# A change to a kernel

A Trainium2 kernel in Tile. Each change is traced through the code before it is run; then its result is given, and at the end why.

## The inputs

From the reference program:

~~~python
D_MODEL = 1024
BATCH = 1
SEQ = 256
DEPTH = 2
F32 = jnp.float32
CTX_LEN = 256
GRID_W = 64
HEAD_DIM = 64
GROUP_WIDTH = D_MODEL // 4
BLOCK = 128
NORM_EPS = 1e-6
ROPE_BASE = 10000.0
SWA_HEADS = GROUP_WIDTH // HEAD_DIM
SWA_KV_HEADS = SWA_HEADS // 2
WINDOW = 128
RET_HEADS = GROUP_WIDTH // HEAD_DIM
RET_CHUNK = 128
DIFF_HEADS = GROUP_WIDTH // HEAD_DIM
DIFF_DIM = HEAD_DIM // 2
LRU_WIDTH = GROUP_WIDTH
LRU_BLOCKS = 4
LRU_BLOCK = LRU_WIDTH // LRU_BLOCKS
CONV_WIDTH = 4
LRU_C = 8.0
D_FF = 2816
N_EXPERTS = 8
TOP_K = 2
D_FF_EXPERT = 3584
PROJ_WIDTHS = (
    SWA_HEADS * HEAD_DIM, SWA_KV_HEADS * HEAD_DIM, SWA_KV_HEADS * HEAD_DIM,
    RET_HEADS * HEAD_DIM, RET_HEADS * HEAD_DIM, RET_HEADS * HEAD_DIM, RET_HEADS * HEAD_DIM,
    DIFF_HEADS * 2 * DIFF_DIM, DIFF_HEADS * 2 * DIFF_DIM, DIFF_HEADS * HEAD_DIM,
    LRU_WIDTH, LRU_WIDTH)
D_IN = sum(PROJ_WIDTHS)
kernel_name = 'hybrid_parallel_heads_dit_block'
~~~

The reference program's inputs, by name, type and shape:

~~~text
x: float32 [1, 256, 1024]
c: float32 [1, 1024]
ctx: float32 [1, 256, 1024]
c_ctx: float32 [1024]
w_ada: float32 [2, 1024, 6144]
b_ada: float32 [2, 6144]
g_norm1: float32 [2, 1024]
g_norm2: float32 [2, 1024]
w_in: float32 [2, 1024, 2816]
w_out: float32 [2, 1024, 1024]
attn_sink: float32 [2, 4]
ret_decay_logit: float32 [2, 2, 4]
ret_gn: float32 [2, 256]
diff_lambda: float32 [2, 4, 32]
diff_gn: float32 [2, 256]
conv_w: float32 [2, 4, 256]
conv_b: float32 [2, 256]
lru_wa: float32 [2, 2, 4, 64, 64]
lru_ba: float32 [2, 2, 256]
lru_wx: float32 [2, 2, 4, 64, 64]
lru_bx: float32 [2, 2, 256]
lru_lambda: float32 [2, 2, 256]
ffn_w1: float32 [1, 1024, 2816]
ffn_w3: float32 [1, 1024, 2816]
ffn_w2: float32 [1, 2816, 1024]
moe_router: float32 [1, 1024, 8]
moe_w1: float32 [1, 8, 1024, 3584]
moe_w3: float32 [1, 8, 1024, 3584]
moe_w2: float32 [1, 8, 3584, 1024]
final_norm: float32 [1024]
~~~

## The kernel

This version passes the check below. Parts that the changes do not touch are left out, as marked.

~~~python
import math
from contextlib import ExitStack, nullcontext
import numpy as np
import concourse.bass as bass
import concourse.tile as tile
from concourse import mybir
F32 = mybir.dt.float32
F32R = mybir.dt.float32r
I32 = mybir.dt.int32
U32 = mybir.dt.uint32
AF = mybir.ActivationFunctionType
ALU = mybir.AluOpType
AX = mybir.AxisListType
PSUM = bass.MemoryType.PSUM
P = 128
D = 1024
KT = D // P
NL = 256
NT = 512
HD = 64
WINDOW = 128
EPS = 1e-6
FF = 2816
NF = FF // P
HF = NF // 2
NE = 8
# ... lines 27 to 35 stand in the diff
NEG = -1e30
GELU_C = math.sqrt(2.0 / math.pi)
_LC = {}
_off = 0
for _l in range(2):
    for _n, _w in (("b_ada", 48), ("g1", 8), ("g2", 8), ("retgn", 2), ("diffgn", 2), ("convw", 8),
                   ("convb", 2), ("ba", 4), ("bx", 4), ("lam", 4), ("sink", 4), ("dec", 8), ("dl", 128)):
        _LC[_l, _n] = (_off, _w)
        _off += _w
for _n, _w in (("final", 8), ("c", 16), ("eps", 1)):
    _LC[0, _n] = (_off, _w)
    _off += _w
NCST = _off
_TA = {n: i * P for i, n in enumerate(("ident", "ones", "half", "r64", "r32"))}
# ... lines 50 to 56 stand in the diff
class Net:
    def __init__(self, ctx, tc, I, out):
        self.ctx, self.tc, self.nc, self.I, self.out = ctx, tc, tc.nc, I, out
        nc = self.nc
        self.uid = 0
        self.const = ctx.enter_context(tc.tile_pool(name="const", bufs=1))
        self.cst = self.const.tile([P, NCST], F32, name="cst")
        self.tab = self.const.tile([P, NTA], F32, name="tab")
        self.X = self.const.tile([P, KT, NT], F32, name="X")
        self.mod = [self.const.tile([P, 48, 2], F32, name=f"mod{l}") for l in range(2)]
        self.amp = [[self.const.tile([P, KT, 2], F32, name=f"amp{l}{i}") for i in range(2)] for l in range(2)]
        self.sc = self.const.tile([P, KT, 32], F32, name="sc")
        nc.sync.dma_start(self.cst, I["cst"])
        nc.sync.dma_start(self.tab, I["tab"])
        for h in range(2):
            nc.sync.dma_start(self.X[:, 4 * h:4 * h + 4], I["xT"][:, 4 * h:4 * h + 4])
        self.nr = [0, 0]
# ... lines 74 to 80 stand in the diff
    def nm(self, s):
        self.uid += 1
        return f"{s}_{self.uid}"
    def c(self, name, l=0, i=None, n=1):
        o, w = _LC[l, name]
        return self.cst[:, o:o + w] if i is None else self.cst[:, o + i:o + i + n]
    def t(self, name, n=P):
        if name in _TR:
            return self.tabr[:, _TR[name]:_TR[name] + n]
        return self.tab[:, _TA[name]:_TA[name] + n]
    def stile(self, tag, dt, base, i):
        n = self.nr[i]
        self.nr[i] += 1
        more = self.extra[1 + i] if self.extra else 0
        own = n % (base + more) >= base
        pool, bufs, t = (self.extra[0], more, tag + "x") if own else (self.stream, base, tag)
        return pool, dict(tag=t, bufs=bufs)
    def dq(self):
# ... lines 99 to 106 stand in the diff
        pool, kw = self.stile("w", F32R, 3, 1)
        return pool.tile([P, 2048], F32R, name=self.nm(name), **kw)
    def split(self, t, n=2048, step=1024):
        if self.wide:
            hi, lo = self.wtile("whi"), self.wtile("wlo")
# ... lines 112 to 121 stand in the diff
            m = min(step, n - c)
            w = self.wtile("w")
            hi, lo = w[:, :1024], w[:, 1024:]
            self.nc.scalar.activation(hi[:, :m], t[:, c:c + m], AF.Copy)
            self.nc.vector.tensor_sub(lo[:, :m], t[:, c:c + m], hi[:, :m].bitcast(F32))
            out.append((hi, lo))
        return out
    def weights(self, src, n=2048, step=1024):
        return self.split(self.raw(src, n), n, step)
    def to_parts(self, hi, lo, src):
        self.nc.scalar.activation(hi, src, AF.Copy)
        return self.nc.vector.tensor_sub(lo, src, hi.bitcast(F32))
    def mm3(self, out, lhi, llo, rhi, rlo, first, last):
        mm = self.nc.tensor.matmul
        mm(out, llo, rhi, start=first, stop=False)
# ... lines 137 to 148 left out
    def ada(self, l, g, scratch):
        nc = self.nc
        st = {}
        def step(k):
            if k == 0:
                st["ps"] = self.ps.tile([P, 512], F32, tag="ada", name=self.nm("ada"), bufs=1)
            w = self.raw(self.I["ada"][l, g, k])
# ... lines 156 to 176 left out
    def ada_first(self, b, scratch):
        nc = self.nc
        ps = self.ps.tile([P, 512], F32, tag="ada", name=self.nm("ada"), bufs=1)
        for h in range(2):
            w = self.raw(self.I["ada0"][b, h])
# ... lines 182 to 190 left out
        nc.vector.reduce_sum(r, pt.rearrange("p (c j r) -> p c r j", j=4, r=32)[:, :, 0:2], AX.X)
# ... lines 192 to 198 left out
    def tick(self, n=1):
        for _ in range(n):
            if self.bg:
                self.bg.pop(0)()
    def mcol(self, l, i, k, s):
        return self.mod[l][:, i * 8 + k, s:s + 1]
    def squares(self, k, n, pool):
        nc = self.nc
        sq = pool("nsq" if k else "nacc")
        nc.scalar.activation(sq[:, :n], self.X[:, k, :n], AF.Square)
# ... lines 209 to 236 left out
    def modulate(self, l, i, n, hhi, hlo, r, k, tmp):
        nc = self.nc
        y = tmp()
        for s in range(n // NL):
            c = slice(s * NL, (s + 1) * NL)
            a, b = self.amp[l][i][:, k, s:s + 1], self.mcol(l, 3 * i, k, s)
            nc.vector.scalar_tensor_tensor(y[:, c], self.X[:, k, c], a, r[:, c], ALU.mult, ALU.mult)
            nc.scalar.activation(hhi[:, k, c], y[:, c], AF.Identity, bias=b)
            nc.vector.scalar_tensor_tensor(hlo[:, k, c], y[:, c], b, hhi[:, k, c].bitcast(F32), ALU.add, ALU.subtract)
    def mixers(self, l, r=None):
        nc, tc, I = self.nc, self.tc, self.I
        full = l == 0
        nq = NT if full else NL
        with ExitStack() as cx:
            mp = cx.enter_context(tc.tile_pool(name=f"mix{l}", bufs=1))
# ... lines 252 to 256 left out
            mk = {"o": lambda: mp.tile([P, KT, NT], F32, tag="o", name=self.nm("o")),
                  "V": lambda: mp.tile([P, 4, 640], F32, tag="V", name=self.nm("V"))}
            mk["o"]()
            mk["V"]()
            self.T("first", "qk")
            steps = [self.vproj(l, ch, hhi, hlo) for ch in range(2)]
            if not full:
                next(steps[0])
# ... lines 265 to 274 left out
            for b in range(4):
                if l == 0 and b < 3:
                    self.ada_first(b + 1, self.T)
                if b == 0 and full:
                    next(steps[0])
                for k in (2 * b, 2 * b + 1):
                    self.modulate(l, 0, NT, hhi, hlo, r, k, lambda: self.T("y", "qk"))
                if b == 3:
                    if not full:
                        self.tick()
                    o, V = mk["o"](), mk["V"]()
                    steps[0].send(V)
                else:
                    next(steps[0])
            nc.scalar.activation(bd[:, 0, :1], hlo[:, KT - 1, :1].bitcast(F32), AF.Copy)
            nc.scalar.activation(self.tm[:, :1], hlo[:, KT - 1, :1].bitcast(F32), AF.Copy)
            nc.sync.dma_start(bd, I["lrubd"][l])
            nc.sync.dma_start(self.tm, I["tabm"])
            for _ in range(4):
                next(steps[1])
            steps[1].send(V)
            cols = self.small(l)
            def proj(w, i, n):
                hi, lo = w[i]
                ps = self.ps.tile([P, 512], F32, tag="mm", name=self.nm("pp"))
                for k in range(KT):
                    s = slice(k * P, (k + 1) * P)
                    self.mm3(ps[:, :n], hi[:, s], lo[:, s], hhi[:, k, :n], hlo[:, k, :n], k == 0, k == KT - 1)
                return ps
            def pair(j, n):
                w = self.weights(I["win"][l, j])
                self.tick(TICKS[l][0][j])
                return [proj(w, i, n) for i in range(2)]
            lx = [self.lru_in(l, j, ps) for j, ps in enumerate(pair(0, NT))]
# ... lines 309 to 319 left out
            w = self.weights(I["wink"][l], 1024)
# ... lines 321 to 325 left out
            for k in range(KT):
                self.to_parts(ohi[:, k, :nq], olo[:, k, :nq], o[:, k, :nq])
            for j in range(4):
                w = self.weights(I["wout"][l, j])
                for i in range(2):
                    m = 2 * j + i
                    hi, lo = w[i]
                    ps = self.ps.tile([P, 512], F32, tag="mm", name=self.nm("po"))
                    for k in range(KT):
                        s = slice(k * P, (k + 1) * P)
                        self.mm3(ps[:, :nq], hi[:, s], lo[:, s], ohi[:, k, :nq], olo[:, k, :nq], k == 0, k == KT - 1)
# ... lines 337 to 342 left out
    def vproj(self, l, ch, hhi, hlo):
# ... lines 344 to 346 left out
        for k0 in range(0, KT, 2):
            if k0 % 4 == 0:
                w = self.weights(self.I["winv"][l, ch, k0 // 4], 1280, 640)
            V = yield
            hi, lo = w[k0 // 2 % 2]
            for tt in range(4):
                ts = slice(tt * P, (tt + 1) * P)
                for k in (k0, k0 + 1):
                    ws = slice((k - k0) * 320, (k - k0 + 1) * 320)
                    mm(pv[tt][:, :320], hhi[:, k, ts], lo[:, ws], start=k == 0, stop=False)
                    mm(pv[tt][:, :320], hhi[:, k, ts], hi[:, ws], start=False, stop=False)
                    mm(pv[tt][:, :320], hlo[:, k, ts], hi[:, ws], start=False, stop=k == KT - 1)
# ... lines 359 to 361 left out
    def residual(self, l, i, m, ps, n):
        for s in range(n // NL):
            sl = slice(s * NL, (s + 1) * NL)
            self.nc.vector.scalar_tensor_tensor(self.X[:, m, sl], ps[:, sl], self.mcol(l, i, m, s),
                                                self.X[:, m, sl], ALU.mult, ALU.add)
    SLOTS = dict(qk=10, a=8, p=5, pt=3, n=3, hn=2)
# ... lines 368 to 389 left out
    def small(self, l):
# ... lines 391 to 411 left out
        nc.vector.reduce_sum(lam[:, 0:2], dl2, AX.X)
# ... lines 413 to 523 left out
    def transpose_p(self, ps, nk):
        nc = self.nc
        out = []
        for i0 in range(0, nk, 2):
            pt = self.ps.tile([P, 512], F32, tag="tp", name=self.nm("ptp"))
            for hd, p in enumerate(ps):
# ... lines 530 to 536 left out
    def blocks(self, full):
        return [(0, 0, 4), (P, 0, 4)] + ([(2 * P, NL, 2), (3 * P, NL, 2)] if full else [])
    def pv(self, po, q0, k0, nk, pts, V, vcols):
        for i in range(nk):
            for hd, vcol in enumerate(vcols):
# ... lines 542 to 544 left out
    def diff(self, l, q, k, V, cols, o, full):
        nc = self.nc
        n = NT if full else NL
        for j in range(2):
            po = self.ps.tile([P, 512], F32, tag="acc", name=self.nm("do"), bufs=1)
            for q0, k0, nk in self.blocks(full):
                w = nk * P
                pw = []
                for h in (2 * j, 2 * j + 1):
                    pm = []
                    mx = self.S("mx", 8, 6)
                    for m in range(2):
# ... lines 557 to 560 left out
                        nc.vector.reduce_max(mx[:, m:m + 1], ps[:, :w], AX.X, negate=True)
# ... lines 562 to 578 left out
    def swa(self, l, q, k, V, cols, o, full):
# ... lines 580 to 582 left out
        for j in range(2):
            po = self.ps.tile([P, 512], F32, tag="acc", name=self.nm("ao"), bufs=1)
            r = j * HD
            for bi, (q0, k0, nk) in enumerate(self.blocks(full)):
                w = nk * P
                pw = []
                for h in (2 * j, 2 * j + 1):
# ... lines 590 to 597 left out
                    nc.vector.reduce_max(mx[:, 0:1], ps[:, :w], AX.X)
# ... lines 599 to 609 left out
    def retention(self, l, q, k, g, V, cols, o, full):
# ... lines 611 to 613 left out
        for i in range(3):
            t = self.T("dist")[:, :384]
            nc.sync.dma_start(t, self.I["dist"][:, i])
            dist.append(t)
        for j in range(2):
            po = self.ps.tile([P, 512], F32, tag="acc", name=self.nm("ro"), bufs=1)
            for h in (2 * j, 2 * j + 1):
# ... lines 621 to 623 left out
                for qs, keys in [(0, ((0, 0), (1, 0), (2, 1), (3, 1)))] + ([(NL, ((2, 0), (3, 0)))] if full else []):
                    for i, (kt, tb) in enumerate(keys):
# ... lines 626 to 641 left out
    def ffn(self, l):
        nc, I = self.nc, self.I
        with self.tc.tile_pool(name="ffn", bufs=1) as fp:
            hhi = self.hp.tile([P, KT, NT], F32R, tag="hhi", name="fhhi")
            hlo = self.hp.tile([P, KT, NT], F32R, tag="hlo", name="fhlo")
            self.extra = (fp, 2, 2)
# ... lines 648 to 655 left out
            for hf in range(2):
# ... lines 657 to 659 left out
                while f < HF:
                    nf = 2 if f == 0 else 1
                    w = [self.weights(I["ffn13"][hf * HF + f + i]) for i in range(nf)]
                    pss = [[self.ps.tile([P, 512], F32, tag=t, name=self.nm("pf")) for t in ("mm", "sc")] for _ in range(nf)]
# ... lines 664 to 666 left out
                    for i, q, k in todo:
                        hi, lo = w[i][q]
                        s = slice(k * P, (k + 1) * P)
                        self.mm3(pss[i][q], hi[:, s], lo[:, s], hhi[:, k, :], hlo[:, k, :], k == 0, k == KT - 1)
                    for i in range(nf):
# ... lines 672 to 674 left out
                        self.to_parts(uhi[:, f + i, :], ulo[:, f + i, :], u)
                    f += nf
                    self.tick()
                for m in range(KT):
                    w = self.weights(I["ffn2"][hf, m], HF * P)
                    ps = self.ps.tile([P, 512], F32, tag=("mm", "sc")[m % 2], name=self.nm("pf2"))
                    for f in range(HF):
                        hi, lo = w[f // 8]
                        s = slice(f % 8 * P, (f % 8 + 1) * P)
                        self.mm3(ps, hi[:, s], lo[:, s], uhi[:, f, :], ulo[:, f, :], f == 0, f == HF - 1)
# ... lines 685 to 689 left out
    def route_start(self, l):
        nc, rp = self.nc, self.rp
        st = self.rt = {}
        mk = st["mk"] = lambda name, shape, dt=F32: rp.tile(shape, dt, name=name)
        st["tab"] = mk("tabs", [P, NTS])
        st["rw"] = mk("rw", [P, KT, NE])
        nc.sync.dma_start(st["tab"], self.I["tabs"])
        nc.sync.dma_start(st["rw"], self.I["router"])
        bias = mk("rbias", [P, NE])
        def step(half):
# ... lines 700 to 706 left out
            for tt in range(2):
                nc.scalar.activation(self.X[:, 4 * half:4 * half + 4, NL + tt * P:NL + (tt + 1) * P],
                                     pt.rearrange("p (k c) -> p k c", k=4), AF.Copy)
            pb = self.ps.tile([P, 512], F32, tag="ada", name=self.nm("shr"), bufs=1)
            for i in range(4):
                nc.tensor.matmul(pb[:, :NE], sh[:, i * P:(i + 1) * P], st["rw"][:, 4 * half + i], start=i == 0, stop=i == 3)
            if half == 0:
                nc.vector.tensor_copy(bias, pb[:, :NE])
            else:
                nc.vector.tensor_add(bias, bias, pb[:, :NE])
        st["bias"] = bias
        return [lambda: step(0), lambda: step(1)]
    def route_step(self, l, m):
        nc, st = self.nc, self.rt
        x = self.X[:, m, :NL]
        if m == 0:
            st["lg"] = [self.ps.tile([P, 512], F32, tag="tp", name=self.nm("lgt")) for _ in range(2)]
# ... lines 724 to 734 left out
        for tt in range(2):
            zz = z[:, tt * P:(tt + 1) * P]
            nc.tensor.matmul(st["lg"][tt][:, :NE], zz, st["rw"][:, m], start=m == 0, stop=m == KT - 1)
            nc.tensor.transpose(st["zt"][2 * tt + m // 4][:, m % 4 * P:(m % 4 + 1) * P], zz, self.t("ident"))
    def route(self, l):
        nc, st = self.nc, self.rt
        mk = st["mk"]
        tab = st["tab"]
        upper, io8 = tab[:, :P], tab[:, P:P + 8]
# ... lines 744 to 746 left out
        rs = st["rs"] = mk("rrs", [P, 2])
        nc.scalar.activation(rs, ps[:, :2], AF.Sqrt, bias=self.c("eps"), scale=1.0 / D)
        nc.vector.reciprocal(rs, rs)
        M = mk("M", [P, 2, NE])
        gate = mk("gate", [P, 2, NE])
        T2 = range(2)
        lg, mx, fx, w, oh = ([mk(f"{n}{tt}", sh) for tt in T2] for n, sh in (
            ("lgt", [P, NE]), ("mx", [P, 8]), ("fx", [P, 8]), ("w", [P, 4]), ("oh", [P, 2, NE])))
        ix = [mk(f"ix{tt}", [P, 8], U32) for tt in T2]
        for tt in T2:
            nc.vector.scalar_tensor_tensor(lg[tt], st["lg"][tt][:, :NE], rs[:, tt:tt + 1], st["bias"], ALU.mult, ALU.add)
# ... lines 758 to 760 left out
            nc.vector.tensor_scalar(oh[tt][:, 1], io8, fx[tt][:, 1:2], None, ALU.is_equal)
            nc.vector.scalar_tensor_tensor(M[:, tt], io8, fx[tt][:, 0:1], oh[tt][:, 1], ALU.is_equal, ALU.add)
# ... lines 763 to 766 left out
        pm = mk("pm", [P, 2, NE])
        nc.vector.tensor_scalar(pm, M, -4096.0, 4096.0, ALU.mult, ALU.add)
        self.rows(0, M[:, :, 0])
        nc.vector.tensor_add(pm, pm, ps[:, 0:16].rearrange("p (t e) -> p t e", t=2))
        nc.vector.tensor_add(pm[:, 1], pm[:, 1], ps[:, 16:24])
        tot = mk("tot", [P, 2, NE])
        nc.vector.tensor_copy(tot.rearrange("p t e -> p (t e)"), ps[:, 16:32])
        st["top"], st["fx"] = (mx, oh, w), fx
        st["lists"] = tot, pm, gate
        self.spos, self.sgate = ([[v[:, tt, 0:1]] for tt in T2] for v in (pm, gate))
    def rows(self, half, after):
        nc, st = self.nc, self.rt
        late = st["mk"](f"late{half}", [P, 2])
        nc.vector.scalar_tensor_tensor(late, after, 0.0, st["rs"], ALU.mult, ALU.add)
        for tt in range(2):
            xs = self.X[:, 4 * half:4 * half + 4, NL + tt * P:NL + (tt + 1) * P]
            zt = st["zt"][2 * tt + half].rearrange("p (k c) -> p k c", k=4)
            ins = nc.vector.scalar_tensor_tensor(xs, zt, late[:, tt:tt + 1], xs, ALU.mult, ALU.add)
        return ins
    def gates(self):
        nc, st = self.nc, self.rt
        T2 = range(2)
        mx, oh, w = st["top"]
        gate = st["lists"][2]
        for tt in T2:
            nc.vector.tensor_sub(w[tt][:, 0:1], mx[tt][:, 1:2], mx[tt][:, 0:1])
            nc.scalar.activation(w[tt][:, 1:2], w[tt][:, 0:1], AF.Exp)
            nc.vector.tensor_scalar(w[tt][:, 2:3], w[tt][:, 1:2], 1.0, None, ALU.add)
            nc.vector.reciprocal(w[tt][:, 2:3], w[tt][:, 2:3])
            nc.vector.tensor_mul(w[tt][:, 3:4], w[tt][:, 1:2], w[tt][:, 2:3])
            nc.vector.tensor_scalar(oh[tt][:, 0], st["tab"][:, P:P + 8], st["fx"][tt][:, 0:1], w[tt][:, 2:3],
                                    ALU.is_equal, ALU.mult)
            nc.vector.scalar_tensor_tensor(gate[:, tt], oh[tt][:, 1], w[tt][:, 3:4], oh[tt][:, 0], ALU.mult, ALU.add)
# ... lines 800 to 806 stand in the diff
        ln = mk("len", [P, NE])
        nc.vector.tensor_add(ln, tot[:, 0], tot[:, 1])
        nc.vector.tensor_add(key, key, ln)
        kf = key.unsqueeze(1).to_broadcast([P, NE, NE])
        ke = key.unsqueeze(2).to_broadcast([P, NE, NE])
        nc.vector.tensor_tensor(cmp, kf, ke, ALU.is_gt)
        nc.vector.reduce_sum(rank, cmp, AX.X)
        perm = mk("perm", [P, NE, NE])
        nc.vector.tensor_tensor(perm, rank.unsqueeze(1).to_broadcast([P, NE, NE]),
                                io8.unsqueeze(2).to_broadcast([P, NE, NE]), ALU.is_equal)
        def by_slot(name, v):
            tmp = mk(name + "_t", [P, NE, NE])
            nc.vector.tensor_mul(tmp, perm, v.unsqueeze(1).to_broadcast([P, NE, NE]))
            r = mk(name, [P, NE])
            nc.vector.reduce_sum(r, tmp, AX.X)
# ... lines 822 to 834 stand in the diff
                at[tt] += [r[:, q:q + 1] for q in range(1, NE)]
    def places(self, s, base, width):
        nc, mo = self.nc, self.mo
        G = mo.tile([P, 2, P], F32, tag="G", name=self.nm("G"), bufs=2)
        sp = mo.tile([P, 4], F32, tag="spb" if s == 1 else "sp", name=self.nm("spb"),
                     bufs=2 if s == 1 else 3)
        for tt in range(2):
            at = self.spos[tt][s]
            if base:
                nc.vector.tensor_scalar(sp[:, tt:tt + 1], at, float(-base), None, ALU.add)
# ... lines 845 to 854 stand in the diff
        else:
            xs = [mo.tile([P, KT, P], F32R, tag=f"x{i}{big}{width if big else ''}", name=self.nm("xg"),
# ... lines 857 to 863 stand in the diff
                for tt in range(2):
                    nc.tensor.matmul(px[:, k * width:(k + 1) * width], self.X[:, kk, NL + tt * P:NL + (tt + 1) * P],
                                     G[:, tt, :width], start=tt == 0, stop=tt == 1)
            v = px.rearrange("p (k c) -> p k c", k=nk)
            sl = slice(part * nk, (part + 1) * nk)
# ... lines 869 to 882 stand in the diff
        for tt in range(2):
            nc.tensor.matmul(pt[:, NL:NL + 1], G[:, tt], self.sgate[tt][s], start=tt == 0, stop=tt == 1)
        self.acopy(GT, pt[:, :NL])
        nc.vector.tensor_copy(sp[:, 2:3], pt[:, NL:NL + 1])
        return xs, GT, sp[:, 2:3]
    def combine(self, l, n, y, GT, gc, last=False):
        nc, mo = self.nc, self.mo
        yh = mo.tile([P, 512], F32R, tag="yh", name=self.nm("yh"), bufs=2)
        yl = mo.tile([P, 512], F32R, tag="yl", name=self.nm("yl"), bufs=2)
        nc.scalar.activation(yh, y, AF.Copy, scale=gc)
        nc.vector.scalar_tensor_tensor(yl, y, gc, yh.bitcast(F32), ALU.mult, ALU.subtract)
        for m2 in range(2):
            pool, tag = (self.hpp, "h") if last else (self.aux, "x")
# ... lines 896 to 903 left out
    def combine_pair(self, l, y, GT, gc, last=False):
        nc, mo = self.nc, self.mo
        yh = mo.tile([P, 512], F32R, tag="yh", name=self.nm("yh"), bufs=2)
        yl = mo.tile([P, 512], F32R, tag="yl", name=self.nm("yl"), bufs=2)
        nc.scalar.activation(yh, y, AF.Copy, scale=gc)
        nc.vector.scalar_tensor_tensor(yl, y, gc, yh.bitcast(F32), ALU.mult, ALU.subtract)
        for n in range(2):
            r = slice(n * 64, (n + 1) * 64)
            for m2 in range(2):
                pool, tag = (self.hpp, "h") if last else (self.aux, "x")
                pc = pool.tile([P, 512], F32, tag=tag, name=self.nm("pc"))
                for i in range(2):
                    ms = slice((2 * m2 + i) * P, (2 * m2 + i + 1) * P)
                    o = pc[:, i * NL:(i + 1) * NL]
                    nc.tensor.matmul(o, yl[r, ms], GT[r], start=True, stop=False)
# ... lines 919 to 927 stand in the diff
                   start=kh + kk == 0, stop=kh == 1 and kk == 3)
    def hidden_pair(self, a):
        nc, mo = self.nc, self.mo
        pt = self.hpp.tile([P, 512], F32, tag="h", name=self.nm("ht"))
        for i in range(4):
            nc.tensor.transpose(pt[:, i * P:(i + 1) * P], a[:, i * P:(i + 1) * P], self.t("ident"))
        v = pt.rearrange("p (f w c) -> p f w c", f=4, w=2)
        h = mo.tile([P, 4, 64], F32, tag="hn", name=self.nm("hn"), bufs=2)
        nc.scalar.activation(h, v[:, :, 0], AF.Silu)
        nc.vector.tensor_mul(h, h, v[:, :, 1])
# ... lines 938 to 944 stand in the diff
                   start=j == 0 and f == 0, stop=j == NCH - 1 and f == 3)
    def up(self, expert, j, wi, kh, blocks, pss):
# ... lines 947 to 953 stand in the diff
            for x, i, kk in todo:
                mm(ps, xs[x][:, 4 * kh + kk], ws[kk // 2][i][:, kk % 2 * 512:(kk % 2 + 1) * 512],
                   start=kh == 0 and (x, i, kk) == todo[0], stop=kh == 1 and (x, i, kk) == todo[-1])
    def hidden(self, acts):
        nc, mo = self.nc, self.mo
        parts = []
        for a in acts:
            pt = self.hpp.tile([P, 512], F32, tag="h", name=self.nm("ht"))
            hh = mo.tile([P, 4, P], F32R, tag="hh", name=self.nm("hh"), bufs=2)
            if len(a) == 1:
                for i in range(4):
                    nc.tensor.transpose(pt[:, i * P:(i + 1) * P], a[0][:, i * P:(i + 1) * P], self.t("ident"))
                hl = mo.tile([P, 4, P], F32R, tag="hl", name=self.nm("hl"), bufs=2)
                self.to_parts(hh, hl, pt.rearrange("p (f c) -> p f c", f=4))
                parts.append((hh, hl))
            else:
# ... lines 970 to 973 left out
                m = mo.tile([P, 256], F32, tag="nm", name=self.nm("nm"), bufs=1)
                nc.scalar.activation(m, pt[:, :256], AF.Silu)
                nc.vector.tensor_mul(m, m, pt[:, 256:])
                self.to_parts(hh[:, :, :64], hh[:, :, 64:], m.rearrange("p (f c) -> p f c", f=4))
                parts.append((hh,))
# ... lines 979 to 985 stand in the diff
            todo.sort(key=lambda t: (t[2], t[0], -t[1]))
            for x, i, f in todo:
                mm(yn, hs[x][:, f], ws[f // 2][i][:, f % 2 * 512:(f % 2 + 1) * 512],
# ... lines 989 to 1004 stand in the diff
            return s, j, self.hidden_pair(acts) if paired(caps[s]) else self.hidden(acts)
        def finish(todo, n):
            s, j, parts = todo
            st = state[s]
            if paired(caps[s]):
                if n:
                    return
                if j == 0:
                    st["y"] = self.ytile()
                self.down_pair(order[s], j, parts, st["y"])
                if j == NCH - 1:
                    self.combine_pair(l, st["y"], *st["blocks"][0][1:], last=s == steps[-1][0])
                return
            if len(st["blocks"]) == 1:
                if j == n == 0:
                    st["y"] = [self.ytile() for _ in range(2)]
                self.down(order[s], j, n, parts, lambda b: st["y"][n], j == 0, j == NCH - 1)
                if j == NCH - 1:
                    self.combine(l, n, st["y"][n], *st["blocks"][0][1:], last=s == steps[-1][0])
                return
            ys = []
            def temp(b):
                ys.append(self.ytile())
                return ys[b]
            if j == n == 0:
                st["acc"] = [mo.tile([P, D], F32, tag="yacc", name=self.nm("yacc"), bufs=2) for _ in parts]
            self.down(order[s], j, n, parts, temp, True, True)
            for acc, y, b in zip(st["acc"], ys, st["blocks"]):
                c = acc[:, n * 512:(n + 1) * 512]
                if j == 0:
                    nc.vector.tensor_copy(c, y)
                else:
                    nc.vector.tensor_add(c, c, y)
                if j == NCH - 1:
                    self.combine(l, n, c, *b[1:])
        for i, (s, j) in enumerate(steps):
            start(s)
            blocks = state[s]["blocks"]
# ... lines 1043 to 1045 left out
            end = i == len(steps) - 1
            if paired(caps[s]):
                ps = self.hpp.tile([P, 512], F32, tag="h", name=self.nm("ph"))
                x = blocks[0][0][0]
                self.up_pair(order[s], j, 0, x, ps)
                if todo and not end:
                    finish(todo, 0)
                self.up_pair(order[s], j, 1, x, ps)
                a = mo.tile([P, 512], F32, tag="act", name=self.nm("act"), bufs=4)
                self.acopy(a, ps)
                if todo:
                    if end:
                        finish(todo, 0)
                    finish(todo, 1)
                todo = (s, j, a)
                if i + 3 < len(steps):
                    start(steps[i + 3][0])
                continue
            pss = []
            for kh in range(2):
                self.up(order[s], j, 0, kh, blocks, pss)
            for ps, b in zip(pss, blocks):
                a = mo.tile([P, 512], F32, tag="act", name=self.nm("act"), bufs=4)
# ... lines 1069 to 1071 left out
            self.up(order[s], j, 1, 0, blocks, pss)
            if todo and not end:
                finish(todo, 0)
            self.up(order[s], j, 1, 1, blocks, pss)
            for a, ps, b in zip(acts, pss, blocks):
                if len(b[0]) > 1:
                    nc.vector.tensor_mul(a[0], a[0], ps)
                else:
                    a.append(mo.tile([P, 512], F32, tag="act", name=self.nm("act"), bufs=4))
                    nc.vector.tensor_copy(a[1], ps)
            if todo:
                if end:
                    finish(todo, 0)
                finish(todo, 1)
            todo = (s, j, acts)
# ... lines 1087 to 1128 stand in the diff
                n = nc.values_load(self.ci[0:1, s:s + 1], min_val=0, max_val=NL)
                with tc.If(n > 0):
                    self.slots(l, [(s, j) for j in range(NCH)], order, ((P,),) * NE, OVER[s])
            self.finish()
    def finish(self):
        nc, mo = self.nc, self.mo
        mk = lambda name: mo.tile([P, 2, NL], F32, tag="act", name=self.nm(name), bufs=4)
        pc = self.ytile()
        for k in range(0, KT, 2):
            sq = mk("fq")
            nc.scalar.activation(sq, self.X[:, k:k + 2, :NL], AF.Square)
            if k == 0:
                d = self.const.tile([P, 8], F32, tag="rs", name=self.nm("rs"), bufs=2)
                nc.scalar.activation(d[:, :1], sq[:, 0, :1], AF.Sqrt)
            for i in range(2):
                nc.tensor.matmul(pc[:, :NL], self.t("ones"), sq[:, i], start=k + i == 0, stop=k + i == KT - 1)
        r = mk("fr")[:, 0]
        nc.scalar.activation(r, pc[:, :NL], AF.Sqrt, bias=self.c("eps"), scale=1.0 / D)
        nc.vector.reciprocal(r, r)
        for k in range(0, KT, 2):
            o = mk("fo")
            for i in range(2):
                nc.vector.scalar_tensor_tensor(o[:, i], self.X[:, k + i, :NL], self.c("final", 0, k + i), r,
                                               ALU.mult, ALU.mult)
            nc.sync.dma_start(self.out[:, k:k + 2], o)
def backbone(ctx, tc, I, out, stop=None, dump=None):
    net = Net(ctx, tc, I, out)
    net.rp = ctx.enter_context(tc.tile_pool(name="route", bufs=1))
    net.stream = ctx.enter_context(tc.tile_pool(name="stream", bufs=2))
    p = ExitStack()
    net.ps = p.enter_context(tc.tile_pool(name="psg", bufs=2, space=PSUM))
    with tc.tile_pool(name="hp", bufs=1) as net.hp:
        net.silu_c()
        net.mixers(0)
        if stop == 0:
            tc.nc.sync.dma_start(dump, net.X)
# ... lines 1165 to 1167 left out
        net.extra = None
        if stop == 1:
            tc.nc.sync.dma_start(dump, net.X)
# ... lines 1171 to 1173 left out
        if stop == 2:
            tc.nc.sync.dma_start(dump, net.X)
# ... lines 1176 to 1181 left out
def _constants():
    f = np.float32
    i = np.arange(P)
    tab = np.zeros((P, NTA), f)
    tr = np.zeros((P, NTR), f)
    ts = np.zeros((P, NTS), f)
    tab[:, _TA["ident"]:][:, :P] = np.eye(P)
    tab[:, _TA["ones"]:][:, :P] = 1.0
    tab[:, _TA["half"]:][:, :2] = (i[:, None] // HD) == np.arange(2)[None, :]
    ts[:, :P] = i[:, None] < i[None, :]
    tr[:, _TR["iota"]:][:, :P] = i[None, :]
    for name, d in (("r64", 64), ("r32", 32)):
        r = np.zeros((P, P), f)
        for o in range(P):
            if o % d < d // 2:
                r[o + d // 2, o] = -1.0
            else:
                r[o - d // 2, o] = 1.0
        tab[:, _TA[name]:][:, :P] = r
    tr[:, _TR["iota64"]:][:, :P] = i[None, :] % 64
# ... lines 1202 to 1208 stand in the diff
    def put(name, ang, rep):
        tm[:, _TM["cos" + name]:][:, :NL] = np.tile(np.cos(ang).astype(f).T, (rep, 1))
        tm[:, _TM["sin" + name]:][:, :NL] = np.tile(np.sin(ang).astype(f).T, (rep, 1))
    def axial(dim):
        row = np.repeat(np.arange(NL // 64, dtype=f), 64)
        col = np.tile(np.arange(64, dtype=f), NL // 64)
# ... lines 1215 to 1224 left out
    return tab, tr, ts, tm, dist
def layout(inputs):
# ... lines 1227 to 1253 left out
    r["tab"], r["tabr"], r["tabs"], r["tabm"], r["dist"] = _constants()
# ... lines 1255 to 1272 left out
    for g, name in enumerate(("lru_wa", "lru_wx")):
# ... lines 1274 to 1284 left out
    r["router"] = np.ascontiguousarray(a["moe_router"][0].reshape(KT, P, NE).transpose(1, 0, 2))
    moe = np.empty((NE, NCH, 6, P, 2048), f)
    for i, name in enumerate(("moe_w1", "moe_w3")):
        m = a[name][0].reshape(NE, 2, 4, P, NCH, 512).transpose(0, 4, 1, 3, 2, 5)
        moe[:, :, 2 * i:2 * i + 2] = m.reshape(NE, NCH, 2, P, 2048)
    m = a["moe_w2"][0].reshape(NE, NCH, 4, P, 2, 512).transpose(0, 1, 4, 3, 2, 5)
    moe[:, :, 4:6] = m.reshape(NE, NCH, 2, P, 2048)
    r["moe"] = moe
    return r
def kernel(**inputs):
# ... lines 1295 to 1297 left out
    arrays, I = {}, {}
    for name, v in layout(inputs).items():
        arrays[f"in_{name}"] = v
        I[name] = nc.dram_tensor(f"in_{name}", v.shape, mybir.dt.from_np(v.dtype), kind="ExternalInput").ap()
    out = nc.dram_tensor("out_0", (P, KT, NL), F32, kind="ExternalOutput").ap()
    with tile.TileContext(nc) as tc, ExitStack() as ctx:
        backbone(ctx, tc, I, out)
# ... lines 1305 to 1307 left out
~~~

## The check

Each version is built for the chip and then run in the instruction-level simulator with its race detector on. The run must end, and the outputs must be finite and agree with the reference within bounds. A version can fail by a data race, a semaphore race, a deadlock, NaN or inf, wrong values, a read of memory that it has not written, or a refusal by the build. The simulator fills memory that was never written with NaN and refuses most reads of bytes that still belong to an earlier tile. Tile gives a tile its slot at its first write; tiles of one tag take their slots in the order in which the code first writes them, while other ready work may be reordered; a deadlock over slots is found when the kernel is built.

## Change 1, to the kernel above

~~~diff
--- before.py
+++ after.py
@@ -27,9 +27,12 @@
 FE = 3584
 NCH = FE // 512
 CAPS = ((128,), (128, 64), (128,), (128,), (64,), (64,), (64,), (64,))
-ORDER = ((0, 4), (7, 1), (0, 2), (7, 1), (0, 1), (7, 1), (2, 3), (7, 1), (2, 3), (7, 1), (2, 1), (3, 2), (7, 1), (3, 3),
-         (7, 1), (3, 2), (1, 1), (4, 3), (1, 1), (4, 3), (1, 1), (4, 1), (5, 2), (1, 1), (5, 3), (1, 1), (5, 2), (6, 1),
-         (1, 1), (6, 3), (1, 1), (6, 3))
+SHORT = ((64,), (128, 64), (128,), (64,), (64,), (64,), (64,), (64,))
+ORDER = ((0, 7), (4, 3), (1, 1), (4, 4), (1, 1), (5, 4), (1, 1), (5, 3), (2, 7), (6, 1), (1, 1), (6, 4), (1, 1),
+         (6, 2), (3, 7), (7, 2), (1, 1), (7, 3), (1, 1), (7, 2))
+ORDER_SHORT = ((0, 3), (1, 1), (0, 3), (2, 1), (0, 1), (3, 2), (1, 1), (3, 3), (2, 1), (3, 2), (4, 1), (1, 1), (4, 3),
+               (2, 1), (4, 3), (1, 1), (5, 3), (2, 1), (5, 3), (1, 1), (5, 1), (6, 2), (2, 1), (6, 3), (1, 1), (6, 2),
+               (7, 1), (2, 1), (7, 3), (1, 1), (7, 1), (2, 1), (7, 2))
 OVER = tuple(sum(c) for c in CAPS)
 def paired(caps):
     return caps == (64,)
@@ -50,7 +53,7 @@
 NTA = P * len(_TA)
 _TR = {n: i * P for i, n in enumerate(("iota", "iota64", "fold"))}
 NTR = P * len(_TR)
-NTS = P + 24
+NTS = P + 32
 _TM = {"ma": 0, "mb": P, "cosA": 256, "sinA": 512, "cosR": 768, "sinR": 1024, "cosD": 1280, "sinD": 1536}
 NTM = 1792
 TICKS = (((0,) * 8, 0, 1, 1), ((0,) * 8, 0, 1, 2))
@@ -74,7 +77,8 @@
         self.bg = []
         self.extra = None
         self.wide = 0
-        self.nw = 0
+        self.pre = {}
+        self.ring = []
         self.ndq = 0
     def acopy(self, o, i):
         self.nc.scalar.activation(o, i, AF.Copy)
@@ -99,8 +103,12 @@
         self.ndq += 1
         return self.nc.scalar if self.ndq <= 8 and self.ndq % 2 else self.nc.sync
     def raw(self, src, n=2048):
-        pool, kw = self.stile("raw", F32, 3, 0)
-        t = pool.tile([P, 2048], F32, name=self.nm("raw"), **kw)
+        if self.ring:
+            t = self.ring[self.nr[0] % len(self.ring)]
+            self.nr[0] += 1
+        else:
+            pool, kw = self.stile("raw", F32, 3, 0)
+            t = pool.tile([P, 2048], F32, name=self.nm("raw"), **kw)
         self.dq().dma_start(t[:, :n], src)
         return t
     def wtile(self, name):
@@ -112,10 +120,7 @@
             for c in range(0, n, self.wide):
                 c = slice(c, c + self.wide)
                 self.nc.scalar.activation(hi[:, c], t[:, c], AF.Copy)
-                self.nw += 1
-                at = self.urgent if self.nw <= 2 else self.urgent2 if self.nw <= 5 else None
-                with self.tc.issue_after(at) if at else nullcontext():
-                    self.nc.vector.tensor_sub(lo[:, c], t[:, c], hi[:, c].bitcast(F32))
+                self.nc.vector.tensor_sub(lo[:, c], t[:, c], hi[:, c].bitcast(F32))
             return [(hi[:, c:c + step], lo[:, c:c + step]) for c in range(0, n, step)]
         out = []
         for c in range(0, n, step):
@@ -800,7 +805,8 @@
     def rank(self):
         nc, st = self.nc, self.rt
         mk, tab = st["mk"], st["tab"]
-        io8, low, over = tab[:, P:P + 8], tab[:, P + 8:P + 16], tab[:, P + 16:P + 24]
+        io8, low = tab[:, P:P + 8], tab[:, P + 8:P + 16]
+        over, short = tab[:, P + 16:P + 24], tab[:, P + 24:P + 32]
         tot, pm, gate = st["lists"]
         key, cmp, rank = mk("key", [P, NE]), mk("cmp", [P, NE, NE]), mk("rank", [P, NE])
         nc.vector.tensor_scalar(key, low, 1e-3, None, ALU.mult)
@@ -822,13 +828,16 @@
             return r
         order = by_slot("order", io8)
         count = by_slot("count", ln)
-        self.oi, self.ci = mk("oi", [P, NE], I32), mk("ci", [P, NE + 1], I32)
+        self.oi, self.ci = mk("oi", [P, NE], I32), mk("ci", [P, NE + 2], I32)
         nc.vector.tensor_copy(self.oi, order)
-        more = mk("more", [P, NE + 1])
-        nc.vector.tensor_sub(more[:, :NE], count, over)
-        nc.vector.tensor_scalar(more[:, :NE], more[:, :NE], 0.0, None, ALU.max)
-        nc.vector.reduce_sum(more[:, NE:], more[:, :NE], AX.X)
+        more = mk("more", [P, NE + 2])
+        for c, v in ((NE + 1, short), (NE, over)):
+            nc.vector.tensor_sub(more[:, :NE], count, v)
+            nc.vector.tensor_scalar(more[:, :NE], more[:, :NE], 0.0, None, ALU.max)
+            nc.vector.reduce_sum(more[:, c:c + 1], more[:, :NE], AX.X)
         nc.vector.tensor_copy(self.ci, more)
+        self.rows(1, self.rt["lists"][1][:, :, 0])
+        self.gates()
         for n, v, at in (("sp", pm, self.spos), ("sg", gate, self.sgate)):
             for tt in range(2):
                 r = by_slot(f"{n}{tt}", v[:, tt])
@@ -845,10 +854,10 @@
                 at = sp[:, tt:tt + 1]
             nc.vector.tensor_scalar(G[:, tt], self.t("iota" if width == P else "iota64"), at, None, ALU.is_equal)
         return G, sp
-    def gather(self, s, base, width, first=None, whole=False):
+    def gather(self, s, base, width, first=False, whole=False):
         nc, mo, aux = self.nc, self.mo, self.aux
         big = "b" if s == 1 else ""
-        G, sp = first or self.places(s, base, width)
+        G, sp = self.places(s, base, width)
         GT = mo.tile([P, NL], F32R, tag="GT" + big, name=self.nm("GT"), bufs=2 if big else 3)
         if whole:
             xs = [mo.tile([P, KT, 64], F32, tag="xn", name=self.nm("xn"), bufs=2)]
@@ -857,7 +866,7 @@
                           bufs=1 if big else 2) for i in range(2 if width == P else 1)]
         nk = 512 // width
         for part in range(KT // nk):
-            pool, tag = (aux, "x") if part == 0 or not first else (self.hpp, "h")
+            pool, tag = (self.hpp, "h") if part and first else (aux, "x")
             px = pool.tile([P, 512], F32, tag=tag, name=self.nm("px"))
             for k in range(nk):
                 kk = part * nk + k
@@ -869,14 +878,9 @@
             if whole:
                 self.acopy(xs[0][:, sl], v)
             elif width == P:
-                ins = self.to_parts(xs[0][:, sl], xs[1][:, sl], v)
-                if first and part == 1:
-                    self.urgent2 = ins.ins
+                self.to_parts(xs[0][:, sl], xs[1][:, sl], v)
             else:
                 self.to_parts(xs[0][:, sl, :64], xs[0][:, sl, 64:], v)
-        if first:
-            with self.tc.issue_after(self.urgent):
-                self.gates()
         pt = aux.tile([P, 512], F32, tag="x", name=self.nm("gt"))
         for tt in range(2):
             nc.tensor.transpose(pt[:, tt * P:(tt + 1) * P], G[:, tt], self.t("ident"))
@@ -919,9 +923,13 @@
                     nc.tensor.matmul(o, yh[r, ms], GT[r], start=False, stop=True)
                 for i in range(2):
                     self.residual(l, 5, 4 * n + 2 * m2 + i, pc[:, i * NL:(i + 1) * NL], NL)
+    def part(self, expert, j, i):
+        if isinstance(expert, int) and (j, i) in self.pre:
+            return self.pre.pop((j, i))
+        return self.raw(self.I["moe"][expert, j, i])
     def up_pair(self, expert, j, kh, x, ps):
         mm = self.nc.tensor.matmul
-        ws = [self.raw(self.I["moe"][expert, j, 2 * wi + kh]) for wi in range(2)]
+        ws = [self.part(expert, j, 2 * wi + kh) for wi in range(2)]
         for kk in range(4):
             for wi in range(2):
                 mm(ps[64 * wi:64 * wi + 64], x[:, 4 * kh + kk], ws[wi][:, kk * 512:(kk + 1) * 512],
@@ -938,7 +946,7 @@
         return h
     def down_pair(self, expert, j, h, y):
         mm = self.nc.tensor.matmul
-        ws = [self.raw(self.I["moe"][expert, j, 4 + n]) for n in range(2)]
+        ws = [self.part(expert, j, 4 + n) for n in range(2)]
         for f in range(4):
             for n in range(2):
                 mm(y[64 * n:64 * n + 64], h[:, f], ws[n][:, f * 512:(f + 1) * 512],
@@ -947,7 +955,7 @@
         mm = self.nc.tensor.matmul
         if kh == 0:
             pss += [self.hpp.tile([P, 512], F32, tag="h", name=self.nm("ph")) for _ in blocks]
-        ws = self.weights(self.I["moe"][expert, j, 2 * wi + kh])
+        ws = self.split(self.part(expert, j, 2 * wi + kh))
         for ps, (xs, *_) in zip(pss, blocks):
             todo = [(x, i, kk) for x in range(len(xs)) for i in range(2) for kk in range(4) if x + i < 2]
             todo.sort(key=lambda t: (t[2], t[0], -t[1]))
@@ -979,7 +987,7 @@
         return parts
     def down(self, expert, j, n, parts, y, first, last):
         mm = self.nc.tensor.matmul
-        ws = self.weights(self.I["moe"][expert, j, 4 + n])
+        ws = self.split(self.part(expert, j, 4 + n))
         for b, hs in enumerate(parts):
             yn = y(b)
             todo = [(x, i, f) for x in range(len(hs)) for i in range(2) for f in range(4) if x + i < 2]
@@ -989,16 +997,12 @@
                    start=first and (x, i, f) == todo[0], stop=last and (x, i, f) == todo[-1])
     def ytile(self):
         return self.yp.tile([P, 512], F32, tag="y", name=self.nm("y"))
-    def slots(self, l, steps, order, caps, base=0, first=None):
+    def slots(self, l, steps, order, caps, base=0, first=False):
         nc, mo = self.nc, self.mo
         state, todo = {}, None
         def start(s):
-            if s and len(self.spos[0]) == 1:
-                self.rank()
-            if s not in order:
-                order[s] = nc.values_load(self.oi[0:1, s:s + 1], engines=[mybir.EngineType.SP], min_val=0, max_val=NE - 1)
             if s not in state:
-                state[s] = dict(blocks=[self.gather(s, base + b * P, w, None if state else first, paired(caps[s]))
+                state[s] = dict(blocks=[self.gather(s, base + b * P, w, first and not state, paired(caps[s]))
                                         for b, w in enumerate(caps[s])])
         def hidden(todo):
             s, j, acts = todo
@@ -1087,42 +1091,51 @@
             if i + 3 < len(steps):
                 start(steps[i + 3][0])
         todo = hidden(todo)
-        self.wide = 1024
         for n in range(2):
             finish(todo, n)
-        self.wide = 2048
     def experts(self, cx, l, ps):
         nc, tc = self.nc, self.tc
         pool = lambda name, bufs, **kw: cx.enter_context(tc.tile_pool(name=name, bufs=bufs, **kw))
         mo = self.mo = pool("moe", 1, reuse_waits="tile")
-        self.extra = (mo, 4, 3)
-        self.wide = 2048
+        self.extra = (mo, 6, 1)
         mk = lambda tag, bufs, shape, dt: mo.tile(shape, dt, tag=tag, name=self.nm("first"), bufs=bufs)
         mk("G", 2, [P, 2, P], F32)
         mk("GT", 3, [P, NL], F32R)
         mk("sp", 3, [P, 4], F32)
+        self.ring = [mo.tile([P, 2048], F32, name=self.nm("raw")) for _ in range(6)]
+        self.ring += [self.stream.tile([P, 2048], F32, tag="raw", name=self.nm("raw"), bufs=3) for _ in range(3)]
+        self.nr[0] = 0
+        pre = {(i // 6, j): self.raw(self.I["moe"][0, i // 6, j]) for i, j in enumerate((0, 2, 1, 3, 4, 5, 0, 2, 1))}
         mk("x0", 2, [P, KT, P], F32R)
         mk("x1", 2, [P, KT, P], F32R)
         mk("act", 4, [P, 512], F32)
         mk("nm", 1, [P, 256], F32)
-        mk("rawx", 4, [P, 2048], F32)
         self.tabr = mo.tile([P, NTR], F32, name="tabr2")
-        mk("wx", 3, [P, 2048], F32R)
+        mk("wx", 1, [P, 2048], F32R)
         nc.sync.dma_start(self.tabr, self.I["tabr"])
-        first = self.places(0, 0, P)
-        self.urgent = self.rows(1, first[0][:, :, 0]).ins
+        self.rank()
         ps.close()
         self.yp = pool("yp", 4, space=PSUM, reuse_waits="tile")
         self.hpp = pool("hpp", 3, space=PSUM, reuse_waits="tile")
         self.aux = pool("aux", 1, space=PSUM, reuse_waits="tile")
         order = {0: 0}
-        steps = []
-        nxt = [0] * NE
-        for e, n in ORDER:
-            steps += [(e, nxt[e] + i) for i in range(n)]
-            nxt[e] += n
-        self.slots(l, steps, order, CAPS, first=first)
-        self.finish()
+        for s in range(1, NE):
+            order[s] = nc.values_load(self.oi[0:1, s:s + 1], engines=[mybir.EngineType.SP], min_val=0, max_val=NE - 1)
+        def all_slots(caps, chunks):
+            steps = []
+            nxt = [0] * NE
+            for e, n in chunks:
+                steps += [(e, nxt[e] + i) for i in range(n)]
+                nxt[e] += n
+            assert nxt == [NCH] * NE
+            self.pre = dict(pre)
+            self.slots(l, steps, order, caps, first=True)
+            self.finish()
+        long = nc.values_load(self.ci[0:1, NE + 1:NE + 2], min_val=0, max_val=2 * NL)
+        with tc.If(long > 0) as c:
+            all_slots(CAPS, ORDER)
+        with c.Else():
+            all_slots(SHORT, ORDER_SHORT)
         more = nc.values_load(self.ci[0:1, NE:NE + 1], min_val=0, max_val=2 * NL)
         with tc.If(more > 0):
             for s in range(NE):
@@ -1202,7 +1215,8 @@
     tr[:, _TR["fold"]:][:, :64] = i[:, None] % 64 == np.arange(64)[None, :]
     ts[:, P:P + 8] = np.arange(8)
     ts[:, P + 8:P + 16] = [1e7, 700, 600, 500, 400, 300, 200, 100]
-    ts[:, P + 16:] = OVER
+    ts[:, P + 16:P + 24] = OVER
+    ts[:, P + 24:] = [sum(b) if b != a else 1024 for a, b in zip(CAPS, SHORT)]
     tm = np.zeros((P, NTM), f)
     tm[:, _TM["ma"]:][:, :P] = np.where(i[None, :] <= i[:, None], 0.0, NEG)
     tm[:, _TM["mb"]:][:, :P] = np.where(i[None, :] >= i[:, None], 0.0, NEG)
~~~

### Trace

1. The hunks in order.
- Constants: new `SHORT`, `ORDER`, `ORDER_SHORT`; `NTS` grows to P+32.
- `__init__`: `nw` replaced by `pre`, `ring`.
- `raw`: with a ring, DMAs into `ring[nr[0] % 9]` and allocates nothing.
- `split`: wide branch loses `issue_after`.
- `rank`: new `short` columns; `ci` and `more` are [P,10]; `rows(1)` and `gates()` move here.
- `gather`: always calls `places`; `first` is a bool choosing PSUM tag "h" or "x"; `gates` call removed.
- `part`: hands out preloaded tiles; used by `up_pair`, `down_pair`, `up`, `down`.
- `slots`: `rank`, `values_load` and the `wide` assignments leave.
- `experts`: `extra=(mo,6,1)`, `wide` stays 0, nine ring tiles, nine preloads, If/Else around `all_slots`.
- `_constants`: fills the `over` and `short` columns.

2. Do the schedules give 7 chunks (NCH = 3584/512) per slot? `ORDER`: slot 0: 7; 4: 3+4; 5: 4+3; 2: 7; 6: 1+4+2; 3: 7; 7: 2+3+2; slot 1: seven single entries. `ORDER_SHORT`: slot 0: 3+3+1; 3: 2+3+2; 4: 1+3+3; 5: 3+3+1; 6: 2+3+2; 7: 1+3+1+2; slots 1 and 2: seven single entries each. The assert holds.

3. Which branch runs? `short` is [64,1024,1024,64,1024,1024,1024,1024], since only slots 0 and 3 differ. `long > 0` when slot 0 or slot 3 holds more than 64 tokens. There are 512 assignments over 8 experts, mean 64. Slot 0 is pinned to expert 0 by the 1e7 key; slot 3 is the third of the other seven. The data decides, so both branches are traced. In the loop `for c, v in ((NE + 1, short), (NE, over))`, `over` runs last, so `more[:, :8]` keeps the overflow counts for the per-slot If. Columns 8 and 9 are both written before the copy to `ci`. With `long == 0` the counts of slots 0 and 3 are at most 64, so `OVER` as base misses no token.

4. Moved reads in `rank`. `rows(1, pm[:, :, 0])` reads `pm`, `rs` and PSUM `zt`, all written in `route`/`route_step`; `self.rank()` stands before `ps.close()`, so `zt` is live. `gates()` writes `gate` before `by_slot("sg…")` and before slot 0's matmul on `self.sgate`. `late = after*0 + rs` is finite because `pm` is finite.

5. Preload keys. The list (0,2,1,3,4,5,0,2,1) puts (0,0),(0,2),(0,1),(0,3),(0,4),(0,5),(1,0),(1,2),(1,1) in ring positions 0 to 8; `nr[0]` ends at 9. Only `order[0] = 0` is an int, so only slot 0 pops. The hazard is new: a ring tile keeps its identity, so a later `raw` into a position whose preloaded part is still unpopped is an ordinary write, and the later read would get the wrong weights without any race.

6. If branch, CAPS, slot 0 of 128 wide. `up(…,wi,kh)` asks for part `2*wi+kh`. Step (0,0): parts 0,1,2,3 pop positions 0,2,1,3; no todo. Step (0,1): parts 0,1,2 pop positions 6,8,7; `finish(todo,0)` pops (0,4), position 4; `up(j=1,1,1)` needs (1,3), not preloaded: `raw`, nr 9, position 0, already split; `finish(todo,1)` pops (0,5), position 5. All nine are popped at nr = 10. From then on each `raw` is followed by its `split`, or in the paired slots 4 to 7 by its matmuls, before its position comes round again, so every reuse has its readers earlier in program order. This branch is clean.

7. Else branch, SHORT, slot 0 paired. `all_slots` is traced a second time in the same Python run; it restores `self.pre = dict(pre)` but not `self.nr[0]`, which is reset only before the preloads. Its value after the If branch: each of the 56 steps takes 6 parts (four up, two down, paired or not; two blocks share `ws`), 336 in all, 9 popped, so 327 `raw` calls. nr = 9+327 = 336, and 336 mod 9 = 3. `finish()` calls no `raw`.
- Step (0,0): `up_pair` kh=0 pops (0,0),(0,2), positions 0,1; kh=1 pops (0,1),(0,3), positions 2,3.
- Step (0,1): kh=0 pops (1,0),(1,2), positions 6,7. `finish(todo,0)` runs `down_pair`, popping (0,4),(0,5), positions 4,5. kh=1 pops (1,1), position 8, and loads (1,3) by `raw` into position 3.
- Position 3 held (0,3), read by matmuls in step (0,0). Tile records that write-after-read on the tile.
All nine are popped before that first `raw`, so the offset of 3 overwrites nothing pending. The suspicion closes on the order of calls.

8. Pairs in the ring. `ws` takes two consecutive positions, for example 4,5 for (2,0),(2,2), and the matmuls follow before the next `raw`. Nine positions keep the two distinct at the wrap (8,0). The overflow block loads everything by `raw`, `pre` being empty after the Else trace; it uses `((P,),)` caps, so `raw` then `split`.

9. The non-wide `split` for experts. `t[:, c:c+1024]` goes to `hi = w[:, :1024]`, `lo = w[:, 1024:]`, returning two (hi, lo) pairs, as the wide form did; `ws[kk // 2][i][:, kk % 2 * 512:…]` indexes the same way. `hi` is written by ACT and `lo` by DVE before the matmuls. Slots: `wtile` cycles 3 "w" plus 1 "wx". One `split` takes two tiles, both released after that call's matmuls, so four slots suffice. `mk("wx", 1, …)` matches `bufs=more=1`.

10. Tag "raw". Three stream tiles with bufs=3 are held to the end. With the ring set, `raw` never allocates the tag again, so nothing waits for them. They wait only for earlier mixer raws, whose readers precede.

11. SBUF. The old pool had rawx 4×8 + wx 3×8 = 56 KiB; the new one has 6×8 + 8 = 56 KiB. New tags? `x{i}{big}{width}` depends on s == 1, whose caps are unchanged; "xn" existed. `tabs`, `ci`, `more` grow by tens of bytes.

12. Slots per tag in the new orders. "xn" bufs 2, SHORT: slot 3 starts at step i+3 = 9, i = 6, while slot 0 does its last up at i = 8; two live. Slot 3 occupies steps 9–17, slot 4 starts at step 18, gathered at i = 15; slot 0 is long done. GT bufs 3 in SHORT: slot 2 long-lived plus two paired; slot 4's GT at i = 15 reuses slot 0's, combined at i = 9. PSUM "y" bufs 4, SHORT: slot 2 holds 2, a paired slot 1, slot 1's `temp` needs 2, total 5. When does slot 1's down run? Step 3 is (1,0); its `finish` runs in step 4, (0,3): slot 0 holds 1, slot 2 not started: 3. The next (1,1) is step 11, its finish in step 12, (3,2). Slot 2 took its two at step 8 (finish of step 7); slot 0's is released at step 9; slot 3's was taken at step 10. That is 3 held, one free. `down` writes `ys[0]` for b=0, then `ys[1]` for b=1, which needs the slot of `ys[0]`. Its release needs `tensor_copy/add(c, y)` on DVE, which depends only on b=0's matmuls and `acc`; it is later in program order but not behind the b=1 matmuls on its own engine. The cycle does not close. The old order likewise held 2+1 around slot 7 or 1. In CAPS `ORDER`, slot 1 interleaves only with paired slots; slot 0's two are freed at step 7.

13. Tiles across the If. Ring tiles are written before the If and read and rewritten in both arms; `X` and `out` are written in both. How the builder treats such tiles is not printed, and the Trainium skill does not say. Lines 1043–1045 are left out.

14. Weighing. No printed line gives a certain fault. The riskiest new access is the Else branch's first `raw` into ring position 3 with the unreset counter; it is closed by all nine `self.pre.pop` calls preceding it and by the recorded dependency on that tile. The remaining risk is slot pressure on "y" and the cross-branch tiles at build. The forecast is a pass.

Verdict before the run: it passes the check (chance of passing: 66 in 100).

### Result

The version passed the check. It also gave the right result on a Trainium2 chip.

## Why change 1 passed

A near version deadlocked:

~~~text
DeadlockException: Deadlock detected!
Tile raw_1147_7587 (needed by I-7588, InstDMACopy from kernel.py::107) is waiting for a slot of tag 'rawx' of pool 'moe' (bufs=6); all of that tag's slots are held by raw_1098_7217, raw_1099_7219, raw_1100_7221, raw_1101_7223, raw_1102_7225, raw_1103_7227.
Tile raw_1173_7740 (needed by I-7741, InstDMACopy from kernel.py::107) is waiting for a slot of tag 'raw' of pool 'stream' (bufs=3); all of that tag's slots are held by raw_1104_7229, raw_1105_7231, raw_1106_7233.
If the tiles on a line above must be live at the same time, raise bufs= for their tag or give some of them another tag.
[cut]
~~~

From that version to this one:

~~~diff
--- before.py
+++ after.py
@@ -79,4 +79,5 @@
         self.wide = 0
         self.pre = {}
+        self.ring = []
         self.ndq = 0
     def acopy(self, o, i):
@@ -103,6 +104,10 @@
         return self.nc.scalar if self.ndq <= 8 and self.ndq % 2 else self.nc.sync
     def raw(self, src, n=2048):
-        pool, kw = self.stile("raw", F32, 3, 0)
-        t = pool.tile([P, 2048], F32, name=self.nm("raw"), **kw)
+        if self.ring:
+            t = self.ring[self.nr[0] % len(self.ring)]
+            self.nr[0] += 1
+        else:
+            pool, kw = self.stile("raw", F32, 3, 0)
+            t = pool.tile([P, 2048], F32, name=self.nm("raw"), **kw)
         self.dq().dma_start(t[:, :n], src)
         return t
@@ -832,4 +837,6 @@
             nc.vector.reduce_sum(more[:, c:c + 1], more[:, :NE], AX.X)
         nc.vector.tensor_copy(self.ci, more)
+        self.rows(1, self.rt["lists"][1][:, :, 0])
+        self.gates()
         for n, v, at in (("sp", pm, self.spos), ("sg", gate, self.sgate)):
             for tt in range(2):
@@ -1096,5 +1103,7 @@
         mk("GT", 3, [P, NL], F32R)
         mk("sp", 3, [P, 4], F32)
-        mk("rawx", 6, [P, 2048], F32)
+        self.ring = [mo.tile([P, 2048], F32, name=self.nm("raw")) for _ in range(6)]
+        self.ring += [self.stream.tile([P, 2048], F32, tag="raw", name=self.nm("raw"), bufs=3) for _ in range(3)]
+        self.nr[0] = 0
         pre = {(i // 6, j): self.raw(self.I["moe"][0, i // 6, j]) for i, j in enumerate((0, 2, 1, 3, 4, 5, 0, 2, 1))}
         mk("x0", 2, [P, KT, P], F32R)
@@ -1106,5 +1115,4 @@
         nc.sync.dma_start(self.tabr, self.I["tabr"])
         self.rank()
-        self.rows(1, self.rt["lists"][1][:, :, 0])
         ps.close()
         self.yp = pool("yp", 4, space=PSUM, reuse_waits="tile")
~~~

The weak point is the nine expert-0 weight parts loaded into `pre` before `tc.If(long > 0)`. Each arm runs `self.pre = dict(pre)` and reads all nine, so the tiles stay live through both arms.

In the near version those preloads came from `stile("raw", F32, 3, 0)`, which has 6 "rawx" and 3 "raw" slots: nine tiles in nine slots. The message lists these holders: six, raw_1098_7217 to raw_1103_7227, for 'rawx', and three, raw_1104_7229 to raw_1106_7233, for 'raw'. The new tiles raw_1147_7587 and raw_1173_7740 wait for them. The likely reason that no slot comes free inside the first arm is that the Else arm still has readers; the message does not name them.

The rule comes from the message: tiles of one tag that are live together need as many slots. A deadlock found at build gives no program.

`t = self.ring[self.nr[0] % len(self.ring)]` removes the request: later loads rewrite existing tiles and allocate nothing. The price is that a load could overwrite an unread preload. In both arms the first load is part (1,3). With CAPS it goes to position 0, and with SHORT to position 336 mod 9 = 3; both were read in step (0,0). Which arm the runs took is not shown.

The trace in hindsight. Steps 6, 7 and 10 decided it; 327 loads, 336 and position 3 recount correctly.

Step 12's step numbers hold: in `ORDER_SHORT` step 11 is (1,1), finished in step 12, (3,2), when slot 2's two "y" tiles (taken at step 8) and slot 3's one (taken at step 10) are held. Its appeal to the old order ("likewise held 2+1") gives no support: there slot 1's two `temp` tiles met at most one held tile, three in all, never five over four slots.

Step 12's closure at five "y" tiles over four slots rested on scheduler behaviour, and step 13 on unprinted builder behaviour; the pass settles both for the build and for the arm that ran. Step 3's choice of arm stays open.

To carry over. When tiles are loaded before a `tc.If` and read in both arms, count them against their tag's `bufs` and check whether either arm allocates that tag again. If a fixed ring replaces the allocation, follow its Python counter through both traced arms and check that each rewrite comes after the preload's reader.
